# A change to a kernel

A Trainium2 kernel in raw Bass. Each change is traced through the code before it is run; then its result is given, and at the end why.

## The inputs

From the reference program:

~~~python
D_MODEL = 1024
BATCH = 1
SEQ = 1024
DEPTH = 2
CHUNK = 64
N_META = 16
Q_BLOCK = 128
A_HEADS = 4
A_DH = 64
A_DV = 2 * A_DH
A_QK = A_HEADS * 2 * A_DH
A_W = A_HEADS * A_DV
B_HEADS = 8
B_DH = 64
B_W = B_HEADS * B_DH
EVEN_W = A_W + B_W
EVEN_SPLITS = (A_QK, A_QK, A_W, A_W, B_W, B_W, B_W, B_W)
EVEN_IN = 2 * A_QK + 2 * A_W + 4 * B_W
C_HEADS = 8
C_NOPE = 128
C_ROPE = 64
C_DV = 128
C_QK = C_NOPE + C_ROPE
Q_LORA = 512
KV_LORA = 256
C_W = C_HEADS * C_DV
ODD_SPLITS = (Q_LORA, KV_LORA, C_ROPE, C_W)
ODD_IN = Q_LORA + KV_LORA + C_ROPE + C_W
ROPE_THETA = 10000.0
LN_EPS = 1e-5
RMS_EPS = 1e-6
ALPHA = (2.0 * DEPTH) ** 0.25
BETA = (8.0 * DEPTH) ** -0.25
N_EVEN = (DEPTH + 1) // 2
N_ODD = DEPTH // 2
kernel_name = "hybrid_diff_stickbreak_mla_streaming"
_drawn_inputs = setup_inputs
def setup_inputs(seed: int = 0) -> dict:
    key = jax.random.key(seed)
    k = jax.random.split(key, 18)
    n = jax.random.normal
    f32 = jnp.float32
    return {
        "x": n(k[0], (BATCH, SEQ, D_MODEL), f32),
        "meta": n(k[1], (N_META, D_MODEL), f32),
        "ln_g": 1.0 + 0.02 * n(k[2], (DEPTH, D_MODEL), f32),
        "ln_b": 0.02 * n(k[3], (DEPTH, D_MODEL), f32),
        "ev_w_in": n(k[4], (N_EVEN, D_MODEL, EVEN_IN), f32) * D_MODEL ** -0.5,
        "ev_w_out": n(k[5], (N_EVEN, EVEN_W, D_MODEL), f32) * (EVEN_W ** -0.5 * BETA),
        "ev_lam_q1": 0.1 * n(k[6], (N_EVEN, A_DH), f32),
        "ev_lam_k1": 0.1 * n(k[7], (N_EVEN, A_DH), f32),
        "ev_lam_q2": 0.1 * n(k[8], (N_EVEN, A_DH), f32),
        "ev_lam_k2": 0.1 * n(k[9], (N_EVEN, A_DH), f32),
        "ev_subln": 1.0 + 0.02 * n(k[10], (N_EVEN, A_DV), f32),
        "od_w_in": n(k[11], (N_ODD, D_MODEL, ODD_IN), f32) * D_MODEL ** -0.5,
        "od_q_norm": 1.0 + 0.02 * n(k[12], (N_ODD, Q_LORA), f32),
        "od_w_uq": n(k[13], (N_ODD, Q_LORA, C_HEADS * C_QK), f32) * Q_LORA ** -0.5,
        "od_kv_norm": 1.0 + 0.02 * n(k[14], (N_ODD, KV_LORA), f32),
        "od_w_ukv": n(k[15], (N_ODD, KV_LORA, C_HEADS * (C_NOPE + C_DV)), f32) * KV_LORA ** -0.5,
        "od_w_out": n(k[16], (N_ODD, C_W, D_MODEL), f32) * (C_W ** -0.5 * BETA),
    }
def setup_inputs(seed=0):
    import zlib
    import numpy as np
    out = dict(_drawn_inputs(seed))
    spreads = {}
    factors = {'meta': 4.227,
     'ev_lam_q1': 64.0,
     'ev_lam_k1': 6.28,
     'ev_lam_q2': 4.479,
     'ev_lam_k2': 8.0,
     'ev_subln': 8.0,
     'od_q_norm': 8.0,
     'od_w_uq': 2.98,
     'od_kv_norm': 8.0}
    for name, (base, spread) in spreads.items():
        noise = np.random.default_rng([zlib.crc32(name.encode()), seed]).standard_normal(out[name].shape)
        drawn = base * np.exp(spread * noise) if base else spread * noise
        out[name] = jnp.asarray(drawn.astype(out[name].dtype))
    for name, factor in factors.items():
        out[name] = (out[name] * factor).astype(out[name].dtype)
    return out
~~~

## The kernel

This version passes the check below. Parts that the changes do not touch are left out, as marked.

~~~python
import concourse.bass as bass
from concourse import mybir
from collections import namedtuple
from contextlib import ExitStack
import math
import numpy as np
F32 = mybir.dt.float32
F32R = mybir.dt.float32r
BF16 = mybir.dt.bfloat16
F16 = mybir.dt.float16
ALU = mybir.AluOpType
ACT = mybir.ActivationFunctionType
AX_X = mybir.AxisListType.X
META, SEQ, D = 16, 1024, 1024
TOK = META + SEQ
KD = D // 128
# ... lines 17 to 19 left out
NB = SEQ // 128
A_UNITS, B_UNITS, HEADS = 4, 4, 8
UNITS = A_UNITS + B_UNITS
# ... lines 23 to 34 left out
META_Q = NB
# ... lines 36 to 46 left out
def turns_of(blocks):
    if blocks == [META_Q]:
        return [[0]]
    top = blocks[-1] + 1
    return [[0]] + [[a, a + 1] for a in range(1, top, 2)]
# ... lines 52 to 78 left out
GROUPS, TSTEPS = make_groups()
GROUP_STEPS = {g: [t for t in range(len(TSTEPS)) if TSTEPS[t][0] == g] for g in range(len(GROUPS))}
# ... lines 81 to 85 left out
def unit_groups(layer, u):
    return [g for g in range(len(GROUPS)) if GROUPS[g][0] == layer and GROUPS[g][2] == u]
# ... lines 88 to 96 left out
def before_attention(layer):
# ... lines 98 to 105 left out
    for n, (gate, (kind, c, j)) in enumerate(zip(gates, sums)):
        out += [gate, ("LP", kind, c, j)] + [("LS", *s) for s in sums[n + 2:n + 3]]
        if left:
            out.append(left.pop(0))
        if j == LAT_TILES[kind] - 1:
            out.append(("LQ", kind, c))
            left += [("LR", kind, c)] + [("LM", kind, c, k) for k in range(0, LAT_TILES[kind], 2)]
    for gate in gates[len(sums):]:
# ... lines 114 to 116 left out
def in_attention(layer):
    if layer == 0:
        out = proj("q0", 0)[1:]
        for u in range(UNITS):
            k, v, q = (proj(kind, u + 1) if u + 1 < UNITS else [] for kind in ("k0", "v0", "q0"))
# ... lines 122 to 128 left out
BEFORE, WITHIN = [before_attention(n) for n in range(2)], [in_attention(n) for n in range(2)]
PROJ = [s for s in BEFORE[0] + WITHIN[0] + BEFORE[1] + WITHIN[1] if s[0] == "P"]
TILES = [[s[1:3] for s in BEFORE[n] + WITHIN[n] if s[0] == "P" and s[1] != "rms0" and s[3] == 0] for n in range(2)]
O_STEPS = [("O", 0, b) for b in [META_Q] + list(range(NB))] + [("O", 1, b) for b in range(NB)]
O_AT = {s: n for n, s in enumerate(O_STEPS)}
WEIGHTS = TILES[0] + [("y", n) for n in range(NB + 1)] + TILES[1] + [("y", n) for n in range(NB + 1, 2 * NB + 1)]
# ... lines 135 to 142 stand in the diff
class Lines:
    def __init__(self, banks, table):
        self.table = table
        self.lines, self.ended, self.turns, self.turned = {}, {}, [], {}
# ... lines 147 to 149 left out
    def put(self, engine, line, step, ns, after=(), tail=0, table=None):
        self.lines.setdefault((engine, line), []).append((step, ns, [k for k in after if k], tail, table))
# ... lines 152 to 161 left out
    def run(self):
        while True:
            best = None
            for engine in RANK:
                heads = []
                for rank, line in enumerate(RANK[engine]):
                    steps = self.lines.get((engine, line))
                    at = self.begins(engine, line, steps[0][2]) if steps else None
                    if at is not None:
                        at += self.load(steps[0][4])
                        heads.append((at, rank, line))
                if heads:
                    first = min(heads)[0] + NEAR[engine]
                    at, rank, line = min((h for h in heads if h[0] <= first), key=lambda h: h[1])
# ... lines 176 to 179 left out
            at, engine, line = best
# ... lines 181 to 193 left out
def weave(layer):
    L = Lines(len(TURN_BANKS[layer]), "exp" if layer else None)
# ... lines 196 to 198 left out
    within = WITHIN[layer]
    banks = SCORE_BANKS[layer]
    t0 = s_steps[0][1]
    def last_score(u, c):
        c0, w = CHUNKS[c]
        mine = [s for g in unit_groups(layer, u) for s in score_steps(g) if query_cols(TSTEPS[s[1]][1])[0] < c0 + w]
        return "pe", mine[-1]
# ... lines 206 to 221 left out
        after = [freed(s_steps[n - len(banks)])] if n >= len(banks) else []
# ... lines 223 to 252 left out
    for g in groups:
# ... lines 254 to 273 left out
        if kind == "B":
# ... lines 275 to 278 left out
            if head:
                L.put("pool", "G", y, 700, [("dve", y), evacuated(("P", "g0", u, min(chunk_of(i) for i in blocks))),
                                            evacuated(("P", "g0", u, max(chunk_of(i) for i in blocks)))], 70)
                if u < UNITS - 1:
                    L.put("sp", "F", y, 65, [("pool", y)], 2500)
                    stored.append(y)
# ... lines 285 to 290 left out
        if kind == "A" and g == unit_groups(0, u)[-1]:
# ... lines 292 to 295 left out
        if kind == "C" and g == unit_groups(1, u)[-1] and u + 1 < HEADS:
            L.put("sp", "F", ("L", u + 1), 65, [("dve", y)], 4500)
    n0 = WEIGHT_AT[TILES[layer][-1]] + 1
    first_w = WEIGHT_AT[next(s[1:3] for s in within if s[1] != "rms0" and s[3] == 0)]
    first_split = first_w + 1
    def weight(n):
        kind, u = WEIGHTS[n]
        slot_of = WEIGHTS[n - 2]
        end = ("P", *slot_of, 2) if slot_of[0] != "y" else O_STEPS[slot_of[1]]
        done = [("pe", end)] if end in within or end in FILLS[layer] else []
        stored = []
        if kind == "y":
            stored = [("sp", ("Y", unit_groups(layer, UNITS - 2)[-1]))]
        if n >= first_w + 2:
            L.put("sp", "L", ("LW", n), 65, ([("pool", ("V" if slot_of[0] == "y" else "W", n - 2))] if n - 2 >= first_split else []) + stored, 6500 if kind == "y" and layer else 4500)
        kt = KT_OF.get(kind, KD)
        L.put("pool", "W", ("W", n), 430 * kt, ([("sp", ("LW", n))] if n >= first_w + 2 else []) + done, 70)
        if kind == "y":
            last = ("Y", group_of(layer, O_STEPS[u][2]))
            L.put("pool", "V", ("V", n), 700, [("pool", ("W", n)), ("dve" if layer else "pool", last)], 70)
    for n in range(first_split, n0 + (4 if layer else 2)):
# ... lines 317 to 327 stand in the diff
    if layer == 0:
        for k in range(3):
            v = ("VT", 0, 0, k)
            L.put("pe", "V", v, 330, [], 170)
            L.put_turned(v, ("act", "T", v, 430, [("pe", v)], 100), ("dve", "T", v, 480, [("act", v)], 90))
    first_o = O_STEPS[layer * (NB + 1)]
    turn = {s: n for n, s in enumerate(within)}
    for s in within:
        _, kind, u, c = s
        c0, w = CHUNKS[c]
        before = [read(within[turn[s] - 2])] if turn[s] >= 2 else []
# ... lines 339 to 342 left out
        else:
            if c == 0:
                ready = [("pool", ("W", WEIGHT_AT[kind, u]))] if WEIGHT_AT[kind, u] >= first_split else []
            if kind in ("k0", "kn") and u >= 2:
                end = [last_score(u - 2, 2)]
            if kind in ("q0", "qn", "qr") and u >= 1:
                end = [last_score(u - 1, c)]
# ... lines 350 to 357 left out
        if kind not in NO_HI:
            wait = []
            if kind == "g0" and c == 0 and u >= 1:
                wait = [("dve", ("P", "rms0", u - 1, 2)) if u - 1 < A_UNITS else ("pool", ("Y", unit_groups(0, u - 1)[-1]))]
            if kind == "qr":
                older = [r for r in within[:turn[s]] if r[1] == "qr"]
# ... lines 364 to 378 left out
        if kind in ("v0", "vn") and c == 2:
            old = unit_groups(layer, u - 2)[-1] if u >= 2 else None
            gone = ("pe", ("X", old, len(turns_of(GROUPS[old][4])) - 1)) if old is not None else None
            ready = ("dve", s)
            if layer == 0 and u >= A_UNITS:
                free = ("dve", ("F", u - 2)) if u < A_UNITS + 2 else None
                L.put("pool", "D", ("D", u), 2900, [ready, free, ("pe", ("VT", 0, u - 1, 2))], 70)
                ready = ("pool", ("D", u))
            for k in range(3):
                v = ("VT", layer, u, k)
# ... lines 389 to 395 stand in the diff
        if n > 1:
            o_ready.append(("dve", ("OA", *FILLS[layer][n - 2][1:])))
        for j in range(6 * KD):
            L.put("pe", "p", o if j == 6 * KD - 1 else (*o, j), 232, o_ready, 170)
        if layer:
            L.put("sp", "O", o, 200, [last_score(HEADS - 2, 2), ("pool", ("V", n0))], 5000)
            L.put("dve", "O", ("OA", *o[1:]), 2700, [("pe", o), ("sp", o)], 90)
    return L
def make_orders():
    order = {e: [] for e in RANK}
    def every(step, *engines):
        for e in engines or order:
            order[e].append(step)
    def projected(s):
        if s[0] == "P" and s[1] != "rms0" and s[3] == 0:
            n = WEIGHT_AT[s[1:3]]
            every(("LW", n + 2), "sp")
            every(("W", n + 1), "pool")
        every(s)
    for layer in range(2):
# ... lines 416 to 418 left out
        else:
            for s in O_STEPS[:NB + 1]:
                every(("OA", *s[1:]), "dve")
                every(s, *[e for e in order if e != "pe" or s not in FILLS[0]])
# ... lines 423 to 455 left out
S_CHUNK = {}
# ... lines 457 to 477 left out
T_TURN, RING, _t, _r = {}, {}, 0, 0
# ... lines 479 to 485 left out
        RING[_s[1], _s[2]] = _r
# ... lines 487 to 499 left out
B_GROUPS = [g for g in range(len(GROUPS)) if GROUPS[g][1] == "B"]
GATED = {g: n + 1 for n, g in enumerate(g for g in B_GROUPS if GROUPS[g][3] == 1)}
# ... lines 502 to 513 left out
def trunk_kernel(nc, ht, x, meta, w0, wo0, w1, wuq_n, wuq_r, wukv, wo1, lng, lnb, lam, subln,
                 qnorm, kvnorm, dist, masks, eyeb, rope, out):
    yd = nc.dram_tensor("y_scratch", (2, UNITS, 128, TOK), F32, kind="Internal").ap()
    gd = nc.dram_tensor("gate_scratch", (HEADS, 128, TOK), F32, kind="Internal").ap()
    hd = nc.dram_tensor("h1_scratch", (SEQ, D), F32, kind="Internal").ap()
    ctx = ExitStack()
    with ctx:
        def sem(name):
            return ctx.enter_context(nc.semaphore(name))
        def sb(name, shape, dt, where=ctx):
            return where.enter_context(nc.sbuf_tensor(name, shape, dt))
        with ExitStack() as st:
            big = sb("big", [128, 2, KD, TOK], F32R, st)
        woraw = sb("woraw", [128, 2, KD, TOK], F32)
        wraw = sb("wraw", [128, 2, KD * 128], F32)
        wsp = sb("wsp", [128, 2, 2, KD, 128], F32R)
# ... lines 530 to 533 left out
        stat = sb("stat", [128, 4, 16], F32)
        small = sb("small", [128, 64], F32)
        lamv = sb("lamv", [128, 4, DH], F32)
        eps = sb("eps", [128, 2], F32)
        rmsg = sb("rmsg", [128, 8], F32)
# ... lines 539 to 548 stand in the diff
        distt = sb("distt", [128, TOK], F16, st)
# ... lines 550 to 559 stand in the diff
        st2 = ExitStack()
        xres = sb("xres", [128, 2, D], F32, st2)
        res = sb("res", [128, 2, D], F32, st2)
        lngb = sb("lngb", [128, 2, D], F32, st2)
        st2.close()
        st2 = ExitStack()
        lraw = sb("lraw", [128, QL_T + KVL_T, TOK], F32, st2)
        gtmp = sb("gtmp", [128, 2, TOK], F32, st2)
        st2.close()
        st.close()
        st = ExitStack()
        kh = sb("kh", [128, 2, 2, TOK], F32R, st)
        qh = sb("qh", [128, 2, TOK], F32R, st)
        qpe = sb("qpe", [128, 2, 2, TOK], F32R, st)
        vtok1 = sb("vtok1", [128, 2, 2, 9, 128], F32R, st)
        vt1 = sb("vt1", [128, TOK], F32, st)
        gate1 = sb("gate1", [128, TOK], F32, st)
        ot1 = sb("ot1", [128, TOK], F32, st)
        ring1 = sb("ring1", [128, NRING, 2, 512], F32R, st)
        pb1 = sb("pb1", [128, 2, 2, TOK], F32, st)
        ropet = sb("ropet", [128, 2, TOK], F32, st)
        kpe = sb("kpe", [128, TOK], F32R, st)
        rtmp = sb("rtmp", [128, 2, 352], F32, st)
        lsq = rtmp
        st.close()
        st = ExitStack()
        xres1 = sb("xres1", [128, 2, D], F32, st)
        sb("pad_to_qpe", [128, 6 * TOK - 2 * D], F32, st)
        res1 = sb("res1", [128, 2, D], F32, st)
        sb("pad_to_ropet", [128, 4 * TOK - 2 * D + 4 * 9 * 128 + 3 * TOK + NRING * 1024 + 4 * TOK], F32, st)
        lngb1 = sb("lngb1", [128, 2, D], F32, st)
        st.close()
# ... lines 592 to 594 left out
        L0T = dict(ring=ring, pb=pb, vtok=vtok, vt=vt, gate=gate, ot=ot)
        L1T = dict(ring=ring1, pb=pb1, vtok=vtok1, vt=vt1, gate=gate1, ot=ot1)
        def bufs(layer):
            return L1T if layer else L0T
        names = """consts const_pool x_in_0 x_in_1 x_in_2 x_in_3 x_in_4 x_in_5 x_hi x_split
            w_raw_0 w_raw_1 w_ready y_split wo_hi wo_split_pool wo_split_dve
            wo_in_0 wo_in_1 wo_in_2 wo_in_3 wo_in_4 wo_in_5 wo_in_6 wo_in_7 proj_done proj_hi proj_evac proj_read rms_log rms_inverse q_copied lat_sq lat_sum lat_root lat_norm lat_split
            s_done s_free_dve s_free_act max_ready exp_done inverted v_cleared v_stepped y_gated p_ready_dve p_ready_pool
            tr_done tr_hi tr_lo pv_done o_tmp o_evac sq_done unit_done y_stored_0 y_stored_1
            g_stored_0 g_stored_1 g_loaded lam_exp rope_in lnp_in res_in_0 res_in_1
# ... lines 605 to 610 stand in the diff
            return bank[2 * ((n - (NB + 1) * (n > NB)) % 2) + half]
        def slot(name, n):
            return S[f"{name}_{n % 2}"]
        def arrived(eng, name, n):
            eng.wait_ge(slot(name, n), 16 * (n // 2 + 1))
        def all_arrived(eng, name, count):
            for n in range(max(count - 2, 0), count):
                arrived(eng, name, n)
        block = ctx.enter_context(nc.Block())
        lo_hi = lambda ap: ap.bitcast(F32)
# ... lines 621 to 642 left out
        LAST0 = last_turn("g0", UNITS - 1)
        LAST1 = last_turn("qn", HEADS - 1)
        def last_store(layer):
            return STORE_AT["Y", unit_groups(layer, UNITS - 2)[-1]]
        def group_cols(g):
            blocks = GROUPS[g][4]
            return (0, META) if blocks == [META_Q] else (META + 128 * blocks[0], 256)
        @block.sync
        def _(sp):
            def weights(upto):
                while issued[0] <= min(upto, len(WEIGHTS) - 1):
# ... lines 654 to 657 left out
                    if kind == "y":
                        _, layer, b = O_STEPS[u]
# ... lines 660 to 662 left out
                        dst = wraw[:, n % 2, 0:(KD - 1) * 128].rearrange("p (k c) -> p k c", k=KD - 1)
                        src = yd[layer, 0:KD - 1, :, c0:c0 + 128].rearrange("u p c -> p u c")
                    else:
                        dst, src = wraw[:, n % 2, 0:KT_OF[kind] * 128], w_src(kind, u)
# ... lines 667 to 679 stand in the diff
                sp.dma_start(xin[:, k0:k0 + KD // 2, c0:c0 + w], ht[:, k0:k0 + KD // 2, c0:c0 + w])\
                    .then_inc(S[f"x_in_{n}"], 16)
            sp.dma_start(eyebf[:, :], eyeb).then_inc(S["consts"], 16)
            sp.dma_start(mask[:, :, :], masks).then_inc(S["consts"], 16)
# ... lines 684 to 689 left out
            for s in ORDER["sp"]:
                if s[0] == "LW":
                    weights(s[1])
                if s[0] == "WL":
                    out_weight(*s[1:])
                if s[0] == "P":
                    if s == ("P", "cq", 0, 0):
                        sp.wait_ge(S["tr_lo"], T_TURN[("O", 0, NB - 1), 1] + 1)
                        all_arrived(sp, "h_stored", NB)
# ... lines 699 to 702 left out
                if s in STORE_AT:
                    if s[0] == "F":
                        u = s[1]
                        sp.wait_ge(S["unit_done"], u + 1)
                        dst, src = yd[0, u], ot[:, :]
                    else:
                        layer, kind, u, head, _ = GROUPS[s[1]]
                        c0, w = group_cols(s[1])
                        if kind == "B":
                            sp.wait_ge(S["y_gated"], GATED[s[1]])
# ... lines 713 to 716 left out
                if s[0] == "L":
                    if s[1] == 0:
                        all_arrived(sp, "g_stored", HEADS)
                    else:
                        sp.wait_ge(S["o_evac"], unit_groups(1, s[1] - 1)[-1] + 1)
                    sp.dma_start(gate1[:, :], gd[s[1]]).then_inc(S["g_loaded"], 16)
                if s[0] == "O" and O_AT[s] in (0, NB + 1):
# ... lines 724 to 726 left out
                    else:
                        sp.wait_ge(S["o_evac"], unit_groups(0, UNITS - 1)[-1] + 1)
                    g_, b_ = (lngb1 if layer else lngb)[:, 0, :], (lngb1 if layer else lngb)[:, 1, :]
                    sp.dma_start(g_, lng[layer:layer + 1, :].to_broadcast([128, D])).then_inc(S["lnp_in"], 16)
                    sp.dma_start(b_, lnb[layer:layer + 1, :].to_broadcast([128, D])).then_inc(S["lnp_in"], 16)
                if s[0] == "O":
# ... lines 733 to 740 left out
                    elif layer:
                        sp.wait_ge(S["s_done"], S_CHUNK[GROUP_STEPS[unit_groups(1, HEADS - 2)[-1]][-1], 0, 2] + 1)
# ... lines 743 to 749 left out
        def _(pool):
# ... lines 751 to 765 left out
            def split_weights(upto):
                while split_[0] <= min(upto, len(WEIGHTS) - 1):
# ... lines 768 to 770 left out
                    kt, i = KT_OF.get(kind, KD - 1), STATIONARY.index((kind, u))
                    if i >= 2:
# ... lines 773 to 775 left out
                        else:
                            pool.wait_ge(S["proj_done"], last_turn(*before) + 1)
# ... lines 778 to 786 left out
            def split_last(n):
                _, layer, b = O_STEPS[n]
# ... lines 789 to 792 left out
                else:
                    pool.wait_ge(S["y_gated"], GATED[g])
                w = META if b == META_Q else 128
                split(wsp[:, slot_, 0, KD - 1, 0:w], wsp[:, slot_, 1, KD - 1, 0:w], bufs(layer)["ot"][:, c0:c0 + w])\
                    .then_inc(S["w_ready"], 1)
# ... lines 798 to 804 stand in the diff
                if layer == 0:
                    pool.wait_ge(S["x_split"], len(X_PIECES))
                else:
                    pool.wait_ge(S["proj_done"], last_turn("g1", HEADS - 1) + 1)
                    arrived(pool, "g_stored", HEADS - 2)
                    arrived(pool, "g_stored", HEADS - 1)
                for part in range(2):
                    ins = nc.gpsimd.tensor_scalar(bufs(layer)["vtok"][:, :, part, 0, :],
# ... lines 813 to 817 left out
            def copy_queries(s):
# ... lines 819 to 829 left out
                if gated[0]:
                    pool.wait_ge(S["y_gated"], gated[0])
                q = qst if kind == "q0" else qpe
                for m in range(2):
                    a, b = (0, 64) if kind == "q0" or m == 0 else (64, 0)
                    ins = nc.gpsimd.tensor_scalar(q[b:b + 64, m, :, cc], lo_hi(q[a:a + 64, m, :, cc]), 1.0, 1.0,
# ... lines 836 to 840 left out
            def step_values(u):
# ... lines 842 to 845 left out
                if u > A_UNITS + 1:
                    pool.wait_ge(S["o_evac"], unit_groups(0, u - 2)[-1] + 1)
# ... lines 848 to 857 left out
            def gate_group(g):
# ... lines 859 to 863 left out
                nc.gpsimd.tensor_tensor(ot[:, c0:c0 + w], ot[:, c0:c0 + w], gate[:, c0:c0 + w], ALU.mult)\
                    .then_inc(S["y_gated"], 1)
# ... lines 866 to 934 left out
        def _(act):
            A = nc.scalar.activation
            def split_x():
                for n, (k0, c0, w) in enumerate(X_PIECES):
                    act.wait_ge(S[f"x_in_{n}"], 16)
                    ks = slice(k0, k0 + KD // 2)
                    A(big[:, 0, ks, c0:c0 + w], xin[:, ks, c0:c0 + w], ACT.Copy).then_inc(S["x_hi"], 1)
# ... lines 942 to 955 left out
            def evacuate(s):
# ... lines 957 to 963 left out
                act.wait_ge(S["proj_done"], turn + 1)
# ... lines 965 to 970 left out
                elif kind == "g0":
                    if c == 0 and u >= 1:
                        if u - 1 < A_UNITS:
                            act.wait_ge(S["proj_evac"], last_turn("rms0", u - 1) + 1)
                        else:
                            act.wait_ge(S["y_gated"], GATED[unit_groups(0, u - 1)[-1]])
# ... lines 977 to 984 left out
                elif kind in ("kpe", "qr"):
# ... lines 986 to 990 left out
                    for z in range(4):
                        a = 32 * (z ^ 1)
                        ins = A(rtmp[32 * z:32 * z + 32, 0, 0:w], src[a:a + 32, 0:w], ACT.Copy)
                elif kind == "kn":
                    ins = A(kh[:, u % 2, 0, cc], src[:, 0:w], ACT.Copy)
                elif kind == "qn":
                    ins = A(qh[:, 0, cc], src[:, 0:w], ACT.Copy)
                ins.then_inc(S["proj_hi"], 1)
            def mean_log(s):
                _, _, u, c = s
                c0, w = CHUNKS[c]
                act.wait_ge(S["proj_done"], PTURN[s] + 1)
                A(sq[:, c0:c0 + w], bank[TURN_BANK[s]][:, 0:w], ACT.Ln, bias=eps[:, 0:1], scale=1.0 / 128)\
                    .then_inc(S["rms_log"], 1)
            def inverse_root(u):
                act.wait_ge(S["rms_log"], len(CHUNKS) * (u + 1))
# ... lines 1007 to 1013 stand in the diff
                    g = unit_groups(layer, u - 2)[-1]
                    act.wait_ge(S["pv_done"], RING[g, len(turns_of(GROUPS[g][4])) - 1] + 1)
                if k == 0 and u == 0:
                    act.wait_ge(S["v_cleared"], layer + 1)
                act.wait_ge(S["tr_done"], T_TURN[s] + 1)
                for dst, _, src in v_parts(s, 0):
                    ins = A(dst, src, ACT.Copy)
                ins.then_inc(S["tr_hi"], 1)
            def sigmoids(t, c):
                g, i, slot = TSTEPS[t]
                if GROUPS[g][1] != "B":
                    return
                rows = META if i == META_Q else 128
# ... lines 1027 to 1029 left out
                b = S_CHUNK[t, 0, c]
                act.wait_ge(S["s_done"], b + 1)
                src = bank[S_BANK[b]][0:rows, 0:w]
                A(tb[0:rows, t // 2 % 2, t % 2, c0:c0 + w], src, ACT.Sigmoid, scale=-SCALE64).then_inc(S["s_free_act"], 1)
            def exps(t, m):
                g, i, slot = TSTEPS[t]
                layer, kind, u, head, _ = GROUPS[g]
# ... lines 1037 to 1039 left out
                rows = META if i == META_Q else 128
# ... lines 1041 to 1054 left out
            def turned_weights(g, k):
# ... lines 1056 to 1058 left out
                if r >= NRING:
                    act.wait_ge(S["pv_done"], r - NRING + 1)
                act.wait_ge(S["tr_done"], t + 1)
                A(R[0:rows, r % NRING, 0, 0:w], bank[T_BANK[t]][0:rows, 0:w], ACT.Copy).then_inc(S["tr_hi"], 1)
            def output(g):
# ... lines 1064 to 1067 left out
                act.wait_ge(S["pv_done"], RING[g, len(turns_of(blocks)) - 1] + 1)
                act.wait_ge(S["o_evac"], g)
                A(otmp[:, 0:w], PO[64:128, 0:w], ACT.Copy).then_inc(S["o_tmp"], 1)
# ... lines 1071 to 1078 left out
            def store_block(s):
# ... lines 1080 to 1085 left out
                act.dma_start(dst[128 * b:128 * b + 128, :], (res1 if layer else res)[:, n % 2, :])\
                    .then_inc(slot("h_stored", NB * layer + b), 16)
            def turned_h(s):
                b = s[2]
                c0, w = query_cols(b)
                for k in range(2):
                    t = T_TURN[s, k]
                    act.wait_ge(S["tr_done"], t + 1)
                    A(h1t[:, 0, 4 * k:4 * k + 4, c0:c0 + w],
                      bank[T_BANK[t]][:, :].rearrange("p (j c) -> p j c", j=4)[:, :, 0:w], ACT.Copy).then_inc(S["tr_hi"], 1)
# ... lines 1096 to 1100 left out
            for s in ORDER["act"]:
# ... lines 1102 to 1123 left out
                elif s[0] == "SQ":
                    act.wait_ge(S["o_evac"], unit_groups(0, s[1])[-1] + 1)
# ... lines 1126 to 1129 left out
                    A(sq[:, :], ot[:, :], ACT.Square).then_inc(S["sq_done"], 1)
# ... lines 1131 to 1143 left out
        def _(dve):
# ... lines 1145 to 1162 left out
            def split_x():
                for n, (k0, c0, w) in enumerate(X_PIECES):
                    dve.wait_ge(S["x_hi"], n + 1)
                    ks = slice(k0, k0 + KD // 2)
                    V.tensor_tensor(big[:, 1, ks, c0:c0 + w], xin[:, ks, c0:c0 + w], lo_hi(big[:, 0, ks, c0:c0 + w]),
                                    ALU.subtract).then_inc(S["x_split"], 1)
# ... lines 1169 to 1174 left out
            def evacuate(s):
# ... lines 1176 to 1180 left out
                if kind in NO_HI + ("rms0",):
                    dve.wait_ge(S["proj_done"], turn + 1)
# ... lines 1183 to 1249 left out
            def scores(t, m, c):
# ... lines 1251 to 1261 left out
                dve.wait_ge(S["s_done"], b + 1)
# ... lines 1263 to 1273 left out
            def maxima(t, m):
# ... lines 1275 to 1281 left out
                if kind == "A":
                    dve.wait_ge(S["s_free_dve"], S_FREED[S_CHUNK[t, m, n - 1]])
# ... lines 1284 to 1293 left out
            def weights(t):
# ... lines 1295 to 1310 left out
                elif kind == "B":
                    dve.wait_ge(S["s_free_act"], S_FREED[S_CHUNK[t, 0, len(chunks) - 1]])
# ... lines 1313 to 1315 left out
                else:
                    dve.wait_ge(S["s_free_act"], S_FREED[S_CHUNK[t, 0, len(chunks) - 1]])
# ... lines 1318 to 1322 left out
            def turned_weights(g, k):
# ... lines 1324 to 1327 left out
                V.tensor_tensor(R[0:rows, r % NRING, 1, 0:w], bank[T_BANK[t]][0:rows, 0:w],
                                lo_hi(R[0:rows, r % NRING, 0, 0:w]), ALU.subtract).then_inc(S["tr_lo"], 1)
            def output(g):
                layer, kind, u, head, blocks = GROUPS[g]
                B = bufs(layer)
                c0, w = group_cols(g)
                O = B["ot"]
                if kind == "A":
                    if u >= 1 and g == unit_groups(0, u)[0]:
                        arrived(dve, "y_stored", STORE_AT["F", u - 1])
                    dve.wait_ge(S["pv_done"], RING[g, len(turns_of(blocks)) - 1] + 1)
                    V.tensor_copy(O[:, c0:c0 + w], PO[:, 0:w]).then_inc(S["o_evac"], 1)
# ... lines 1340 to 1342 left out
                if kind == "B":
                    n = STORE_AT["Y", g - 9 - head] + 2 if u == UNITS - 1 else STORE_AT["Y", g + 1 - head]
                    arrived(dve, "y_stored", n - 2)
                    if g == unit_groups(0, A_UNITS)[0]:
# ... lines 1347 to 1349 left out
                    for i in blocks:
                        q0, rows_ = query_cols(i)
                        at = slice(q0 - c0, q0 - c0 + (META if i == META_Q else 128))
                        last = 0 if i == META_Q else i + 1
                        ins = V.scalar_tensor_tensor(out=O[rows, c0 + at.start:c0 + at.stop], in0=PO[0:64, at],
                                                     scalar=vlast[:, u % 2, head, last:last + 1], in1=otmp[:, at],
                                                     op0=ALU.add, op1=ALU.add)
                    ins.then_inc(S["o_evac"], 1)
                else:
                    dve.wait_ge(S["g_loaded"], 16 * (u + 1))
                    dve.wait_ge(S["pv_done"], RING[g, len(turns_of(blocks)) - 1] + 1)
# ... lines 1361 to 1367 stand in the diff
                dve.wait_ge(S["proj_evac"], last_turn("rms0", u) + 1)
                dve.wait_ge(S["rms_inverse"], u + 1)
                V.tensor_tensor(ot[:, :], ot[:, :], sq[:, :], ALU.mult).then_inc(S["unit_done"], 1)
            def add_block(s):
                _, layer, b = s
                n = O_AT[s]
                rows = META if b == META_Q else 128
# ... lines 1375 to 1378 left out
                if n - (NB + 1) * layer >= 2:
                    before = O_STEPS[n - 2]
                    if before[2] != META_Q:
                        arrived(dve, "h_stored", NB * layer + before[2])
# ... lines 1383 to 1394 left out
            def norm_block(s):
                _, layer, b = s
                n = O_AT[s]
                rows = META if b == META_Q else 128
# ... lines 1399 to 1410 left out
            def turned_h(s):
                b = s[2]
                c0, w = query_cols(b)
                for k in range(2):
                    t = T_TURN[s, k]
                    dve.wait_ge(S["tr_hi"], t + 1)
                    V.tensor_tensor(h1t[:, 1, 4 * k:4 * k + 4, c0:c0 + w],
                                    bank[T_BANK[t]][:, :].rearrange("p (j c) -> p j c", j=4)[:, :, 0:w],
                                    lo_hi(h1t[:, 0, 4 * k:4 * k + 4, c0:c0 + w]), ALU.subtract).then_inc(S["tr_lo"], 1)
# ... lines 1420 to 1457 left out
        def _(pe):
# ... lines 1459 to 1468 left out
            def project(s):
# ... lines 1470 to 1476 left out
                if kind == "cq" and u == 0:
                    pe.wait_ge(S["tr_lo"], T_TURN[("O", 0, (c0 + w - 1 - META) // 128), 1] + 1)
                bank_free(s)
                if (kind, u, c) == ("cq", 0, 0):
                    pe.wait_ge(S["y_evac"], NB - 1)
# ... lines 1482 to 1484 left out
                for k in range(kt):
                    if turn < len(CHUNKS) and k % (KD // 2) == 0:
                        pe.wait_ge(S["x_split"], 2 * turn + k // (KD // 2) + 1)
                    for a, b in ((0, 0), (0, 1), (1, 0)):
# ... lines 1489 to 1491 left out
                        if last:
                            ins.then_inc(S["proj_done"], 1)
                        else:
                            yield
            def norm_sum(s):
# ... lines 1497 to 1500 left out
                mm(bank[TURN_BANK[s]][:, 0:w], ones[:, :], sq[:, c0:c0 + w], start=True, stop=True)\
                    .then_inc(S["proj_done"], 1)
# ... lines 1503 to 1527 left out
            def scores(t, m, c):
# ... lines 1529 to 1556 left out
                ins.then_inc(S["s_done"], 1)
            def turn_weights(g, k):
# ... lines 1559 to 1566 left out
                at = 0
# ... lines 1568 to 1577 left out
            def product(g, k):
                layer, kind, u, head, blocks = GROUPS[g]
                B = bufs(layer)
                turns = turns_of(blocks)
                w_all = META if blocks == [META_Q] else 256
                t, r = T_TURN[g, k], RING[g, k]
# ... lines 1584 to 1586 left out
                if k == 0 and g == unit_groups(layer, u)[0]:
                    pe.wait_ge(S["tr_lo"], T_TURN["VT", layer, u, 2] + 1)
                for part in (0, 1):
                    if part == 1:
                        pe.wait_ge(S["tr_lo"], t + 1)
                    at = 0
                    for tile in turns[k]:
                        wide = w_all if (tile == 0 or tile <= blocks[0] + 1) else 128
                        o0 = w_all - wide
                        rows = META if blocks == [META_Q] else 128
                        v = B["vtok"]
# ... lines 1598 to 1601 left out
                        for j, l in enumerate(prods):
                            ins = mm(PO[:, o0:o0 + wide], l, B["ring"][0:rows, r % NRING, part, at:at + wide],
                                     start=(k == 0 and tile == turns[0][0] and part == 0 and j == 0),
                                     stop=(k == len(turns) - 1 and tile == turns[k][-1] and part == 1))
                        at += wide
                ins.then_inc(S["pv_done"], 1)
            def out_block(s):
                _, layer, b = s[:3]
                n = O_AT[s[:3]]
# ... lines 1611 to 1617 stand in the diff
                    pe.wait_ge(S["proj_evac"], (LAST1 if layer else LAST0) + 1)
                else:
                    for b_ in (-1, -2, -3):
                        x_ = len(S_OWNER) + b_ if layer else S_CHUNK[FIRST_C, 0, 0] + b_
                        pe.wait_ge(S["s_free_" + S_OWNER[x_]], S_FREED[x_])
                for half in range(2):
                    dst = out_bank(n, half)
                    for k in range(KD):
                        for a, c in ((0, 0), (0, 1), (1, 0)):
                            last = half == 1 and k == KD - 1 and a == 1
                            ins = mm(dst[:, :], wsp[:, SLOT["y", n], a, k, :], wok[:, c, k, 512 * half:512 * half + 512],
                                     start=(k == 0 and a == 0 and c == 0), stop=(k == KD - 1 and a == 1))
                            if last:
                                ins.then_inc(S["y_done"], 1)
                            else:
                                yield
            def turn_h(s):
                _, layer, b = s
# ... lines 1636 to 1641 stand in the diff
                    for j in range(4):
                        ins = nc.tensor.transpose(bank[T_BANK[t]][:, 128 * j:128 * j + rows],
                                                  res[0:rows, n % 2, 128 * (4 * k + j):128 * (4 * k + j) + 128],
                                                  eye[0:rows, 0:rows])
                    ins.then_inc(S["tr_done"], 1)
            waiting = []
            ahead = None
            for s in ORDER["pe"]:
# ... lines 1650 to 1668 left out
                elif s[0] == "X":
                    product(*s[1:])
                elif s[0] == "O":
# ... lines 1672 to 1679 left out
                    if s[1] == 0:
                        if waiting:
                            turn_h(waiting.pop())
                        waiting.append(s)
                elif s[0] == "OT":
                    turn_h(waiting.pop())
def kernel(**inputs):
# ... lines 1687 to 1713 left out
    wo0 = a["ev_w_out"][0].reshape(KD, 128, D).transpose(1, 0, 2)
    wo1 = a["od_w_out"][0].reshape(KD, 128, D).transpose(1, 0, 2)
# ... lines 1716 to 1726 left out
    arrays = dict(ht=ht, x=a["x"][0], meta=a["meta"], w0=w0, w1=w1, wuq_n=wuq_n, wuq_r=wuq_r, wukv=wukv,
                  wo0=wo0, wo1=wo1, lng=a["ln_g"], lnb=a["ln_b"], lam=lam, subln=a["ev_subln"].reshape(128, 1),
# ... lines 1729 to 1741 left out
~~~

## The check

Each version is built for the chip and then run in the instruction-level simulator with its race detector on. The run must end, and the outputs must be finite and agree with the reference within bounds. A version can fail by a data race, a semaphore race, a deadlock, NaN or inf, wrong values, a read of memory that it has not written, or a refusal by the build. The simulator fills memory that was never written with NaN and refuses most reads of bytes that still belong to an earlier tile.

## Change 1, to the kernel above

~~~diff
--- before.py
+++ after.py
@@ -135,8 +135,9 @@
 WEIGHT_AT = {s: n for n, s in enumerate(WEIGHTS)}
 STATIONARY = WEIGHTS
 WO_ORDER = [list(range(KD)), [6, 7, 4, 5, 0, 1, 2, 3]]
-FILLS = [O_STEPS[:1], O_STEPS[NB + 1:NB + 1 + 2]]
-WO_OWNER = ["dve" if k % 3 == 1 else "pool" for k in range(KD)]
+EARLY_WO = 4
+FILLS = [O_STEPS[:2], O_STEPS[NB + 1:NB + 1 + 2]]
+WO_OWNER = [["dve" if k in (1,2,) else "pool" for k in range(KD)], ["dve" if k % 3 == 1 else "pool" for k in range(KD)]]
 TABLE_NS = 1283
 NEAR = {"pe": 0, "act": 0, "dve": 0, "pool": 0, "sp": 0}
 RANK = {"pe": "SXTVp", "act": "TSEYQPW", "dve": "PTSMCYFWO", "pool": "CDGQVWO", "sp": "FLO"}
@@ -317,11 +318,15 @@
         weight(n)
     for at, k in enumerate(WO_ORDER[layer]):
         gone = ("pe", within[-1]) if layer == 0 or k < QL_T else ("pe", ("P", "vn", HEADS - 1, 2)) if k < QL_T + KVL_T else None
+        pre_x = unit_groups(0, UNITS - 2)[-1]
+        pre_x = ("pe", ("X", pre_x, len(turns_of(GROUPS[pre_x][4])) - 1))
+        if layer == 0 and k < EARLY_WO:
+            gone = last_score(UNITS - 2, 2) if k < 2 else pre_x
         y_in = ("sp", ("LW", n0 + 1)) if layer and k < QL_T else None
-        L.put("sp", "O", ("WL", layer, k), 65, [gone, y_in], 4000 + (1900 * at if layer == 0 else 2200 * max(at - 3, 0)))
+        L.put("sp", "O", ("WL", layer, k), 65, [gone, y_in], 4000 + (1900 * max(at - 3, 0) if layer == 0 else 2200 * max(at - 3, 0)))
         wo = ("WO", layer, k)
-        L.put("act", "W", wo, 950, [("sp", ("WL", layer, k))], 100)
-        if WO_OWNER[k] == "dve":
+        L.put("act", "W", wo, 950, [("sp", ("WL", layer, k)), ("pe", within[-1]) if layer == 0 else None], 100)
+        if WO_OWNER[layer][k] == "dve":
             L.put("dve", "W", wo, 1250, [("act", wo)], 90)
         else:
             L.put("pool", "O", wo, 2400, [("act", wo)], 70)
@@ -389,7 +394,7 @@
                 L.put("pe", "V", v, 330, [ready], 170)
                 L.put_turned(v, ("act", "T", v, 430, [("pe", v), gone], 100), ("dve", "T", v, 480, [("act", v)], 90))
     o_ready = [("pool", ("V", WEIGHT_AT["y", O_AT[first_o]])), evacuated(within[-1])]
-    o_ready += [(WO_OWNER[k], ("WO", layer, k)) for k in range(KD)]
+    o_ready += [(WO_OWNER[layer][k], ("WO", layer, k)) for k in range(KD)]
     for n, o in enumerate(FILLS[layer]):
         if n:
             o_ready = [("pool", ("V", WEIGHT_AT["y", O_AT[o]])), *[freed(x) for x in s_steps[-3:]]]
@@ -539,10 +544,11 @@
         wok = big[:, :, :, 0:D]
         st = ExitStack()
         kst = sb("kst", [128, 2, 2, TOK], F32R, st)
+        ot = sb("ot", [128, TOK], F32, st)
+        vtok = sb("vtok", [128, 2, 2, 9, 128], F32R, st)
         qst = sb("qst", [128, 2, 2, TOK], F32R, st)
         vt = sb("vt", [128, TOK], F32, st)
         gate = sb("gate", [128, TOK], F32, st)
-        ot = sb("ot", [128, TOK], F32, st)
         sq = sb("sq", [128, TOK], F32, st)
         otmp = sb("otmp", [64, 256], F32, st)
         vlast = sb("vlast", [64, 2, 2, NB + 1], F32, st)
@@ -550,10 +556,14 @@
         st2 = ExitStack()
         xin = sb("xin", [128, KD, TOK], F32, st2)
         st2.close()
-        vtok = sb("vtok", [128, 2, 2, 9, 128], F32R, st)
         ring = sb("ring", [128, NRING, 2, 512], F32R, st)
         tb = sb("tb", [128, 2, 2, TOK], F32, st)
         pb = sb("pb", [128, 2, 2, TOK], F32, st)
+        st.close()
+        st = ExitStack()
+        pre = [sb("pre_keys", [128, 2, D], F32, st)]
+        sb("pad_to_values", [128, 5 * TOK - 2 * D], F32, st)
+        pre.append(sb("pre_values", [128, 2, D], F32, st))
         st.close()
         st = ExitStack()
         h1t = sb("h1t", [128, 2, KD, TOK], F32R, st)
@@ -605,6 +615,8 @@
             y_done y_evac ln_stats ln_root h_ready h_stored_0 h_stored_1
             act_step dve_step pool_step""".split()
         S = {n: sem(n) for n in names}
+        def raw_out(layer, k):
+            return pre[k // 2][:, k % 2, :] if layer == 0 and k < EARLY_WO else woraw[:, 1, k, 0:D]
         def out_bank(n, half):
             if n == NB:
                 return bank[(4, 7)[half]]
@@ -667,13 +679,18 @@
                     sp.dma_start(dst, src).then_inc(slot("w_raw", n), 16)
                     issued[0] += 1
             def out_weight(layer, k):
+                if layer == 0 and k == 0:
+                    sp.wait_ge(S["s_done"], S_CHUNK[GROUP_STEPS[unit_groups(0, UNITS - 2)[-1]][-1], 0, 2] + 1)
+                if layer == 0 and k == 2:
+                    g = unit_groups(0, UNITS - 2)[-1]
+                    sp.wait_ge(S["pv_done"], RING[g, len(turns_of(GROUPS[g][4])) - 1] + 1)
                 if layer and k == QL_T + KVL_T:
                     sp.wait_ge(S["y_done"], NB + 1)
                 if layer and k == QL_T:
                     sp.wait_ge(S["proj_done"], last_turn("vn", HEADS - 1) + 1)
-                if k == 0:
+                if k == (0 if layer else EARLY_WO):
                     sp.wait_ge(S["proj_done"], (LAST1 if layer else LAST0) + 1)
-                sp.dma_start(woraw[:, 1, k, 0:D], (wo1 if layer else wo0)[:, k, :]).then_inc(S[f"wo_in_{k}"], 16)
+                sp.dma_start(raw_out(layer, k), (wo1 if layer else wo0)[:, k, :]).then_inc(S[f"wo_in_{k}"], 16)
             issued = [0]
             weights(0)
             for n, (k0, c0, w) in enumerate(X_PIECES):
@@ -798,7 +815,7 @@
                 ready_[0] += 1
             def out_weight(layer, k):
                 pool.wait_ge(S["wo_hi"], KD * layer + WO_ORDER[layer].index(k) + 1)
-                nc.gpsimd.tensor_tensor(wok[:, 1, k, :], woraw[:, 1, k, 0:D], lo_hi(wok[:, 0, k, :]), ALU.subtract)\
+                nc.gpsimd.tensor_tensor(wok[:, 1, k, :], raw_out(layer, k), lo_hi(wok[:, 0, k, :]), ALU.subtract)\
                     .then_inc(S["wo_split_pool"], 1)
                 split_out[0] += 1
             def clear_meta_values(layer):
@@ -1007,7 +1024,9 @@
                 A(sq[:, :], sq[:, :], ACT.Exp, scale=-0.5).then_inc(S["rms_inverse"], 1)
             def out_weight(layer, k):
                 act.wait_ge(S[f"wo_in_{k}"], 16 * (layer + 1))
-                A(wok[:, 0, k, :], woraw[:, 1, k, 0:D], ACT.Copy).then_inc(S["wo_hi"], 1)
+                if layer == 0 and k == 0:
+                    act.wait_ge(S["proj_done"], LAST0 + 1)
+                A(wok[:, 0, k, :], raw_out(layer, k), ACT.Copy).then_inc(S["wo_hi"], 1)
             def turned_v(s):
                 _, layer, u, k = s
                 if k == 0 and u >= 2:
@@ -1361,7 +1380,7 @@
                     V.tensor_tensor(O[:, c0:c0 + w], PO[:, 0:w], gate1[:, c0:c0 + w], ALU.mult).then_inc(S["o_evac"], 1)
             def out_weight(layer, k):
                 dve.wait_ge(S["wo_hi"], KD * layer + WO_ORDER[layer].index(k) + 1)
-                V.tensor_tensor(wok[:, 1, k, :], woraw[:, 1, k, 0:D], lo_hi(wok[:, 0, k, :]), ALU.subtract)\
+                V.tensor_tensor(wok[:, 1, k, :], raw_out(layer, k), lo_hi(wok[:, 0, k, :]), ALU.subtract)\
                     .then_inc(S["wo_split_dve"], 1)
             def gated(s):
                 u = s[1]
@@ -1611,7 +1630,7 @@
                 pe.wait_ge(S["w_ready"], WEIGHT_AT["y", n] + 1)
                 if n in (0, NB + 1):
                     for owner in ("pool", "dve"):
-                        pe.wait_ge(S["wo_split_" + owner], WO_OWNER.count(owner) * (layer + 1))
+                        pe.wait_ge(S["wo_split_" + owner], sum(own.count(owner) for own in WO_OWNER[:layer + 1]))
                 if n > (NB + 1) * layer + 1:
                     pe.wait_ge(S["y_evac"], n - 1)
                 elif n in (0, NB + 1):
@@ -1636,6 +1655,8 @@
                 n = O_AT[s]
                 rows = META if b == META_Q else 128
                 pe.wait_ge(S["h_ready"], n + 1)
+                if b == META_Q:
+                    pe.wait_ge(S["y_gated"], GATED[unit_groups(0, UNITS - 1)[-1]])
                 for k in range(2):
                     t = T_TURN[s, k]
                     pe.wait_ge(S["tr_lo"], T_BEFORE[t] + 1)
~~~

### Trace

1. Hunks in order.
 - Scheduling tables: `EARLY_WO = 4`; `FILLS[0]` grows from one output block to two; `WO_OWNER` becomes a list per layer.
 - `weave`: WL 0 to 3 of layer 0 become ready after unit 6's last score (k<2) or last product (k=2,3); the act "W" step also depends on `within[-1]`.
 - `o_ready` uses the new owner table.
 - Allocation: `ot` and `vtok` move to just after `kst`; new `pre_keys` and `pre_values`; `xin` now precedes `ring`.
 - `raw_out` chooses the landing buffer.
 - sp `out_weight`: new waits on `s_done` and `pv_done`; the `proj_done` wait moves to k=4 in layer 0.
 - pool, act and dve `out_weight`: read `raw_out`; act adds a `proj_done` wait.
 - pe: new `wo_split` counts; `turn_h` for META waits on `y_gated`.

2. Bytes per partition from the base of `st`, after the change: `kst` 0 to 16640, `ot` to 20800, `vtok` (2·2·9·128·4 = 18432) to 39232, `qst` to 55872, `vt` to 60032, `gate` to 64192, `sq` to 68352, `otmp` to 69376, `vlast` to 69520, then `distt` and the rest. `pre_keys` is 8192 bytes at 0. The pad of 5·TOK−2·D floats puts `pre_values` at 5·1040·4 = 20800, exactly the base of `vtok`.

3. Does `pre_keys` touch only dead keys? The first index of `kst` spans 8320 bytes, so 8192 stays in `kst[:, 0]`. The indexing lines of `kst` are left out; layer 1's `kh[:, u % 2, 0, cc]` and the weave's wait on `last_score(u - 2, 2)` indicate slots by unit parity. Unit 6 then owns slot 0, unit 7 slot 1, and no unit 8 refills slot 0. The sp wait names the last step of unit 6's last group, chunk 2. Block 7 reaches column 1040, so three chunks exist there if the pair [6,7] is last. TensorE matmuls complete in program order, so that count covers every earlier unit 6 read.

4. Does `pre_values` touch only dead values? One unit slot of `vtok` is 9216 bytes, and 8192 fits in slot 0. `clear_meta_values` writes `vtok[:, :, part, 0, :]`, consistent with the unit index first. The sp waits for `pv_done` of unit 6's last product before k=2; k=3 follows on the same queue, after that wait has passed. The destroyed zero rows of slot 0 are not needed again in layer 0, and layer 1 clears `vtok1` itself.

5. Can k=0..3 be used before `big` is free? `wok` is `big[:, :, :, 0:D]`, still holding x while projections run. Act's first W waits `proj_done` at `LAST0 + 1` before writing `wok[:, 0, 0, :]`; W runs 0..7, so the wait covers the rest. Pool and dve write `wok[:, 1, k, :]` only after `wo_hi`, which follows. For k=4..7 the DMA goes into `woraw[:, 1, k, 0:D]`, allocated where `big` was after its stack closed, and sp waits `LAST0` at k=4 first. In layer 1 the test is k == 0, as before.

6. Owner counts. Layer 0: dve {1,2} = 2, pool 6. Layer 1: dve {1,4,7} = 3, pool 5. The pe waits become pool 6 and dve 2, then 11 and 5, matching the increments. The DMA waits of 16·(layer+1) per `wo_in_k` still hold with one load per layer. Other uses of `WO_OWNER` could stand only in lines left out.

7. Does moving `xin` expose a new overlap? It takes 33280 bytes and now covers `ring`, `tb` and part of `pb`; `tb`+`pb` alone are 33280, so the extent does not grow past them. The first projections wait on all pieces of `x_split`, scores follow projections, and exps, sigmoids and ring copies follow `s_done` or `tr_done`. Writes there come after the last read of `xin`. `vtok` is no longer under it, and its old wait is merely extra.

8. Do layer 0's output buffers hit new tenants? `h1t` ends at 66560, so `xres` covers 66560 to 74752: the end of `sq`, all of `otmp` and `vlast`, and what follows; `res` and `lngb` lie beyond, over `ring` and later. The printed sp path waits `o_evac` of unit 7's last group before the `lngb` load, and the sp issues O loads after it. The last reads of `otmp` and `vlast` are in the very instruction that increments `o_evac`; `sq` serves units 0 to 3, whose stores wait `unit_done`, and the stepped values of units 4 to 7, which are turned before those units' products. Ordered.

9. Now `h1t` against `ot`, `gate`, `qst`, `vtok`. `ot` sits at tile 4 of `h1t[:, 0]`, column-aligned (16640 = 4·4160), so block b's transposed columns replace `ot` columns that `split_last` read before `w_ready` for that block. `gate` starts at 55872+4160 = 60032, not a multiple of 4160, so META's 16 columns could land in gate columns still wanted. Is that open? `turn_h` for META now waits `y_gated` at unit 7's last group: gate multiplied, all products and scores done. `tr_done`, then act's and dve's writes, follow. `pre` is also dead: `out_block` 0 waited all `wo_split`.

10. Can that wait deadlock PE? With two fills, `turn_h(META)` is emitted when the second O step is handled, possibly inside the attention order. If a unit 7 "X" stood later in PE's list, PE would wait on work behind itself. The second fill starts only after the last three score chunks are freed, then has 48 pieces of 232 ns, 11.1 us, on the lowest rank "p". The remaining T and X steps outrank it and also use PE, stretching the fill. After the last score there remain at least a sigmoid, the weights step and five turns, perhaps about the same span. X is expected first, although the costs of the weights step are left out. `turn_h(META)` already waits `h_ready`, which needs the sp's `o_evac` wait, so the added gate count asks only slightly more: a pool step that depends on dve's output.

11. Banks of fill 2: n=1 gives banks 2 and 3. `out_block(1)` waits `s_free` of the last three score chunks before FIRST_C, the same condition as the weave. Whether a transposition or product bank coincides rests on tables left out; `out_bank(NB)` at 4 and 7 suggests it does not, and layer 1 already uses the same scheme for its second fill. The y1 weight was already woven (`n0 + 2`), and `w_ready` gates its stationary.

12. Weighing. No printed line gives a fault. The riskiest access is META's write into `h1t` over the moved `gate` and `ot`, closed by the `y_gated` wait in `turn_h`. The remaining risk is a PE order in which the last product follows the second fill, a deadlock, with a bank conflict of the early second fill behind it. The forecast is a pass.

Verdict before the run: it passes the check (chance of passing: 76 in 100).

### Result

The version passed the check. It also gave the right result on a Trainium2 chip.

## Why change 1 passed

A near version failed with a data race:

~~~text
RaceCondition: Single-core race (core 0)
WRITE(h1t) without proper synchronization with prior op READ(gate) which is Pool instruction #172, but this WRITE is only synchronized with Pool instructions through #171.
Prior Instruction I-957 :  PL TensorTensor wait:S[o_evac]>=58 out=[dt.float32@ot_set+528:[[1040, 128], [1, 256]]] in=[dt.float32@ot_set+528:[[1040, 128], [1, 256]], dt.float32@gate_set+528:[[1040, 128], [1, 256]]] op=AluOpType.mult  update:S[y_gated]++1
[cut]
~~~

From that version to this one:

~~~diff
--- before.py
+++ after.py
@@ -138,5 +138,5 @@
 EARLY_WO = 4
 FILLS = [O_STEPS[:2], O_STEPS[NB + 1:NB + 1 + 2]]
-WO_OWNER = ["dve" if k % 3 == 1 else "pool" for k in range(KD)]
+WO_OWNER = [["dve" if k in (1,2,) else "pool" for k in range(KD)], ["dve" if k % 3 == 1 else "pool" for k in range(KD)]]
 TABLE_NS = 1283
 NEAR = {"pe": 0, "act": 0, "dve": 0, "pool": 0, "sp": 0}
@@ -327,5 +327,5 @@
         wo = ("WO", layer, k)
         L.put("act", "W", wo, 950, [("sp", ("WL", layer, k)), ("pe", within[-1]) if layer == 0 else None], 100)
-        if WO_OWNER[k] == "dve":
+        if WO_OWNER[layer][k] == "dve":
             L.put("dve", "W", wo, 1250, [("act", wo)], 90)
         else:
@@ -395,5 +395,5 @@
                 L.put_turned(v, ("act", "T", v, 430, [("pe", v), gone], 100), ("dve", "T", v, 480, [("act", v)], 90))
     o_ready = [("pool", ("V", WEIGHT_AT["y", O_AT[first_o]])), evacuated(within[-1])]
-    o_ready += [(WO_OWNER[k], ("WO", layer, k)) for k in range(KD)]
+    o_ready += [(WO_OWNER[layer][k], ("WO", layer, k)) for k in range(KD)]
     for n, o in enumerate(FILLS[layer]):
         if n:
@@ -1631,5 +1631,5 @@
                 if n in (0, NB + 1):
                     for owner in ("pool", "dve"):
-                        pe.wait_ge(S["wo_split_" + owner], WO_OWNER.count(owner) * (layer + 1))
+                        pe.wait_ge(S["wo_split_" + owner], sum(own.count(owner) for own in WO_OWNER[:layer + 1]))
                 if n > (NB + 1) * layer + 1:
                     pe.wait_ge(S["y_evac"], n - 1)
@@ -1656,4 +1656,6 @@
                 rows = META if b == META_Q else 128
                 pe.wait_ge(S["h_ready"], n + 1)
+                if b == META_Q:
+                    pe.wait_ge(S["y_gated"], GATED[unit_groups(0, UNITS - 1)[-1]])
                 for k in range(2):
                     t = T_TURN[s, k]
~~~

The weakest place is the earlier turn of META's normalised block. With `FILLS = [O_STEPS[:2], ...]` the second output block reaches PE earlier, and handling it emits `turn_h` for META. The turned result goes into `h1t`, which lies over `gate`. In bytes, `gate` starts at 60032. Tile 7 of the second half of `h1t` starts at 33280 + 7·4160 = 62400, which is `gate` column 592, so META's 16 columns there replace `gate` columns 592 to 607.

The near version's message names that pair: the Pool multiply of `ot` and `gate` at 528, 256 columns wide (blocks 4 and 5), ending in `y_gated`, against a WRITE of `h1t`. That write was ordered only through Pool #171, the multiply being #172. The writer is likely DVE's `h1t[:, 1, ...]`. Through `h_ready` the turn already follows the `lngb` load, behind `o_evac`, but `o_evac` is only what the multiply waits for, not its completion.

`pe.wait_ge(S["y_gated"], GATED[unit_groups(0, UNITS - 1)[-1]])` covers the multiplies themselves; `tr_done` and `tr_hi` carry the order to ACT and DVE. The rule comes from the message and the code: an overlay needs to be ordered behind the reader's completion, not just behind what the reader waits for. The owner-table edits also differ; none of them adds a wait on `y_gated`, though where they place Pool's splits relative to the multiply rests on lines left out.

The trace in hindsight. The forecast was right. Step 9 decided it: it saw META's columns reach `gate` and closed it with the `y_gated` wait; the recount gives `gate` columns 592 to 607, in the range the near version's message names. Step 10's 48 pieces and 11.1 us, step 6's counts of 6, 2, 11 and 5, and the byte sums of steps 2 and 8 recount correctly. Step 3 (slots of `kst`), step 7 (`NRING`), step 8 (the O loads), step 10 (weights cost) and step 11 (bank tables) rested on left-out lines or estimates. The simulator pass settles step 10's deadlock doubt and step 11's bank doubt for the simulator; the chip run shows only that its result was right.

To carry over. When a step that writes into overlaid memory is moved earlier, map its bytes onto the old tenants and check for a wait on the completion of each old tenant's last reader, not merely on the event that lets that reader start.
